# A change to a kernel

A Trainium2 kernel in raw Bass. Each change is traced through the code before it is run; then its result is given, and at the end why.

## The inputs

From the reference program:

~~~python
D_MODEL = 1024
BATCH = 1
SEQ = 256
DEPTH = 1
PLE_DIM = 256
CONV_WIDTH = D_MODEL // 2
CONV_HEADS = 8
CONV_K = 3
SGU_WIDTH = D_MODEL // 2
SGU_HEADS = 8
SGU_HEAD_DIM = SGU_WIDTH // SGU_HEADS
CHUNK = 128
MIX_WIDTH = CONV_WIDTH + SGU_WIDTH
IN_PROJ_WIDTH = 3 * CONV_WIDTH + 2 * SGU_WIDTH
N_GROUPS = 4
EXPERTS_PER_GROUP = 8
TOP_K_INNER = 2
D_EXPERT = D_MODEL // 2
EPS = 1e-6
CHUNK_2 = 64
CONV_DIM = D_MODEL // 2
CONV_WIDTH_2 = 31
N_HEADS = 8
HEAD_DIM = 64
ATT_DIM = N_HEADS * HEAD_DIM
QBLOCK = 128
D_FF = ((8 * D_MODEL + 3 * 256 - 1) // (3 * 256)) * 256
IN_COLS = 2 * CONV_DIM + 3 * ATT_DIM + 2 * D_MODEL
_drawn_inputs = setup_inputs
def setup_inputs(seed=0):
    out = dict(first_inputs(seed))
    for name, value in second_inputs(seed + 1).items():
        if name != "x":
            out[name + "_2"] = value
    return out
def setup_inputs(seed=0):
    import zlib
    import numpy as np
    out = dict(_drawn_inputs(seed))
    spreads = {}
    factors = {'b_group': 2.791,
     'b_router': 3.754,
     'g_ple': 6.17,
     'conv_ln_b_2': 5.093,
     'b_conv_branch_2': 2.992}
    for name, (base, spread) in spreads.items():
        noise = np.random.default_rng([zlib.crc32(name.encode()), seed]).standard_normal(out[name].shape)
        drawn = base * np.exp(spread * noise) if base else spread * noise
        out[name] = __import__('jax').numpy.asarray(drawn.astype(out[name].dtype))
    for name, factor in factors.items():
        out[name] = (out[name] * factor).astype(out[name].dtype)
    return out
~~~

## The kernel

This version passes the check below. Parts that the changes do not touch are left out, as marked.

~~~python
from contextlib import ExitStack
import numpy as np
import concourse.bass as bass
from concourse import mybir
F32 = mybir.dt.float32
R32 = mybir.dt.float32r
I32 = mybir.dt.int32
ALU = mybir.AluOpType
ACT = mybir.ActivationFunctionType
AX = mybir.AxisListType.X
M, ADD, SUB, MAX = ALU.mult, ALU.add, ALU.subtract, ALU.max
T = 256
D = 1024
# ... lines 14 to 27 stand in the diff
               ("pre2", 8), ("dw_w", 124), ("dw_b", 4), ("ln_g", 4), ("ln_b", 4), ("b_cb", 8), ("post2", 8),
               ("fpre2", 8)):
    VEC[_n] = _at
    _at += _w
N_VEC = _at
def moe_order():
    return [(k, 2 * q + r) for q in range(NP) for k in "gud" for r in range(2)]
# ... lines 35 to 42 left out
class Sig:
    def __init__(self, sem, keys, base=0):
        self.sem, self.keys, self.base, self.done = sem, list(keys), base, 0
        self.n = {k: base + i + 1 for i, k in enumerate(self.keys)}
        self.earlier = None
        assert len(self.n) == len(self.keys)
    def then(self, keys):
        later = Sig(self.sem, keys, self.base + len(self.keys))
        later.earlier = self
        return later
    def at(self, *key):
        return self.sem, self.n[key if len(key) != 1 else key[0]]
    def up(self, *key):
        key = key if len(key) != 1 else key[0]
        assert self.earlier is None or self.earlier.done == len(self.earlier.keys), (key, self.earlier.keys)
        assert self.done < len(self.keys) and self.keys[self.done] == key, (key, self.keys[self.done:self.done + 1])
        self.done += 1
        return self.sem, 1
class Chain:
    def __init__(self, sem):
        self.sem, self.n = sem, 0
    def up(self):
        self.n += 1
        return self.sem, 1
    def at(self):
        return self.sem, self.n
def build(nc, dr, out_ap):
    ctx = ExitStack()
    with ctx:
        def sem(name):
            return ctx.enter_context(nc.semaphore(name))
        def sig(name, keys):
            return Sig(sem(name), keys)
        ring = ctx.enter_context(nc.sbuf_tensor("ring", [128, RING, SLOT], F32))
        ring_at = nc.sbuf_base - 4 * RING * SLOT
# ... lines 78 to 83 stand in the diff
        NAR = 22528
        arena = ctx.enter_context(nc.sbuf_tensor("arena", [128, NAR], F32))
        arena_at = nc.sbuf_base - 4 * NAR
        ps = [ctx.enter_context(nc.psum_tensor(f"ps{i}", [128, 512], F32)) for i in range(8)]
        def A(at, *shape):
            n = 1
            for s in shape:
                n *= s
            assert at + n <= NAR, (at, n)
            v = arena[:, at:at + n]
            if len(shape) == 2:
                v = v.rearrange("p (a b) -> p a b", a=shape[0])
            elif len(shape) == 3:
                v = v.rearrange("p (a b c) -> p a b c", a=shape[0], b=shape[1])
            return v
        def rounded(name, at, *shape):
            return nc.alloc_sbuf_tensor_at(name, [128, *shape], R32, offset=arena_at + 4 * at)
        ident = cst[:, C_ID:C_ID + 128]
        U = cst[:, C_U:C_U + 128]
        tri = cst[:, C_TRI:C_TRI + 128]
# ... lines 104 to 109 stand in the diff
        order = stream()
        index = {k: i for i, k in enumerate(order)}
        moe_at = {k: i for i, k in enumerate(moe_order())}
        ring_sem = [sem(f"ring{i}") for i in range(10)]
        s_half = sem("half")
# ... lines 115 to 123 left out
        def slot(*key):
            return view(place[index[key]][0])
        def loaded(*key):
            k, n = place[index[key]]
            return ring_sem[k], 16 * n
# ... lines 129 to 173 left out
        gu = sig("gu", [(q, k) for q in range(NP) for k in "gu"])
# ... lines 175 to 185 left out
        def split_hi(e, n):
            for i in range(split_to["act"], min(n, len(pieces))):
# ... lines 188 to 190 left out
                elif j == 0:
                    e.wait_ge(*loaded(name, m))
# ... lines 193 to 197 left out
                e.activation(wh(i), raw_piece(i), ACT.Copy).then_inc(*hi.up(i))
            split_to["act"] = max(split_to["act"], min(n, len(pieces)))
        def split_lo(e, n):
            for i in range(split_to["dve"], min(n, len(pieces))):
                e.wait_ge(*hi.at(i))
                e.tensor_tensor(wl(i), raw_piece(i), wh(i), SUB).then_inc(*lo.up(i))
            split_to["dve"] = max(split_to["dve"], min(n, len(pieces)))
        def mm(e, o, l, r, first, final):
            return e.matmul(o, l, r, start=first, stop=final, skip_group_check=True)
        def three(e, out, name, n, j, xh, xl, ready=None, cn=8, sub=None):
# ... lines 208 to 218 left out
            k.then_inc(*proj.up(name, n, j if sub is None else 2 * j + sub))
# ... lines 220 to 236 left out
        def mean(e, out, src, w, ready, key):
            n = len(ready)
            for c in range(n):
                e.wait_ge(*ready[c])
                k = mm(e, out, w, src[:, c, :], c == 0, c == n - 1)
            k.then_inc(*means.up(key))
        means = sig("means", ["r1", "r3", "r4", "r5", "mu", "var", "r6", "r7"])
        roots = sig("roots", ["r1", "rt", "vv", "r2", "r3", "r4", "r45", "rs", "r6", "r7", "o0", "o1"])
        recips = sig("recips", ["r1", "rt", "vv", "r2", "r3", "r4", "r45", "rs", "r6", "r7", "o0", "o1"])
        def root(e, key, dst, src):
            e.activation(dst, src, ACT.Sqrt, bias=eps[:, 0:1]).then_inc(*roots.up(key))
# ... lines 248 to 261 stand in the diff
        Z = A(o + 2048, 4, 258)
        CR = A(o + 3080, 4, 256)
# ... lines 264 to 270 stand in the diff
        MIXH, MIXL = rounded("mix_h", 6144, 8, 256), rounded("mix_l", 4096, 8, 256)
        LB = SM[:, 0:36]
        RT, VS, VM, VV, R2 = (SM[:, x:x + 2] for x in (40, 42, 44, 46, 48))
        R2P = SM[:, 704:708].rearrange("p (n i) -> p n i", n=2)
        wsv = WS[:, 0:4, :].rearrange("p a (h t) -> p (a h) t", h=2)
# ... lines 276 to 279 left out
        u_ = sig("u", range(4))
# ... lines 281 to 284 left out
        cgate = sig("cgate", range(4))
        zx = sig("zx", range(4))
        conv = sig("conv", range(4))
        sgu = sig("sgu", range(4))
        mixed = sig("mixed", range(4))
        mix_h = xg_h.then([4, 5, 6, 7, 0, 1, 2, 3])
        bgate = sig("bgate", range(4))
        mix = xg.then([4, 5, 6, 7, 0, 1, 2, 3])
        wrg = sig("wrg", range(8))
        x1 = sig("x1", [(0, 0), (0, 1), (1, 0), (1, 1)])
        turned = sig("turned", range(4))
# ... lines 296 to 301 stand in the diff
        def mixer_pe(e):
            for j in range(4):
                three(e, ps[3 + j][:, 0:256], "in1", 0, j, XGH, XGL, xg if j == 0 else None)
# ... lines 305 to 316 left out
            for j in range(4):
                e.wait_ge(*u_.at(j))
# ... lines 319 to 321 left out
            for j in range(4):
                b = 3 + j
                e.wait_ge(*zx.at(j))
# ... lines 325 to 329 left out
                k.then_inc(*sgu.up(j))
            for j in range(4):
                e.wait_ge(*cgate.at(j))
                three(e, ps[CB[j]][:, 0:256], "in1", 4, j, XGH, XGL)
        def out1_pe(e):
# ... lines 335 to 337 left out
            def turn(n):
                e.wait_ge(*x1.at(n, 1))
                for q in (2 * n, 2 * n + 1):
                    e.wait_ge(*mixed.at(q))
                    for cc in range(2):
                        for i in range(2):
                            k = e.transpose(ps[3 + q][:, (cc * 2 + i) * 128:(cc * 2 + i) * 128 + 128],
                                            XK[:, i, (2 * q + cc) * 128:(2 * q + cc) * 128 + 128], ident)
                    k.then_inc(*turned.up(q))
# ... lines 347 to 363 left out
        def mixer_dve(e):
# ... lines 365 to 400 left out
            for j in range(4):
                e.wait_ge(*proj.at("in1", 2, j))
                e.tensor_tensor(CR[:, j, :], ps[CB[j]][:, 0:256], R2B, M).then_inc(*cgate.up(j))
                split_lo(e, j + 15)
            for j in range(4):
                z = Z[:, j, 2:258]
                e.wait_ge(*proj.at("in1", 3, j))
                e.wait_ge(*cgate.at(j))
                e.tensor_tensor(z, ps[3 + j][:, 0:256], CR[:, j, :], M).then_inc(*zx.up(j))
                e.wait_ge(*zx.at(j))
                e.tensor_scalar(CR[:, j, :], z, vcol("w_conv", 8 + j), None, M).then_inc(*vc.up())
                for k in (1, 0):
                    e.wait_ge(*vc.at())
                    e.scalar_tensor_tensor(out=CR[:, j, :], in0=Z[:, j, k:k + 256], scalar=vcol("w_conv", 4 * k + j),
                                           in1=CR[:, j, :], op0=M, op1=ADD).then_inc(*vc.up())
                e.wait_ge(*vc.at())
                e.tensor_tensor(CR[:, j, :], CR[:, j, :], R1B, M).then_inc(*conv.up(j))
                split_lo(e, j + 19)
            e.wait_ge(l_bb, 32)
            for j in range(4):
                mj = Z[:, j, 2:258]
                mx = mj.rearrange("p (i t) -> p i t", i=2)
                e.wait_ge(*sgu.at(j))
                e.wait_ge(*conv.at(j))
                e.scalar_tensor_tensor(out=mx[:, 0, :], in0=ps[3 + j][:, 0:128], scalar=vcol("g_sgu", j),
                                       in1=BB[:, j, :], op0=M, op1=ADD).then_inc(*vc.up())
                e.scalar_tensor_tensor(out=mx[:, 1, :], in0=ps[3 + j][:, 128:256], scalar=vcol("g_sgu", j),
                                       in1=BB[:, j, :], op0=M, op1=ADD).then_inc(*vc.up())
# ... lines 429 to 431 left out
            for j in range(4):
                e.wait_ge(*mix_h.at(4 + j))
                e.tensor_tensor(MIXL[:, 4 + j, :], Z[:, j, 2:258], MIXH[:, 4 + j, :], SUB).then_inc(*mix.up(4 + j))
            for j in range(4):
# ... lines 436 to 438 left out
                e.tensor_tensor(MIXL[:, j, :], CR[:, j, :], MIXH[:, j, :], SUB).then_inc(*mix.up(j))
# ... lines 440 to 443 left out
        def out1_dve(e):
            e.wait_ge(l_wr, 16)
            for c in range(8):
                e.tensor_scalar(wr[:, c, :], wr[:, c, :], vcol("g_ffn", c), None, M).then_inc(*wrg.up(c))
            def part(n, i):
                x = XK[:, i, n * 512:n * 512 + 512]
                e.wait_ge(*proj.at("out1", n, i))
                e.tensor_tensor(x, x, ps[CB[2 * n + i]][:, :], ADD).then_inc(*x1.up(n, i))
            def copied(q):
                e.wait_ge(*turned.at(q))
# ... lines 454 to 456 left out
            part(0, 0)
            part(0, 1)
            part(1, 0)
# ... lines 460 to 465 stand in the diff
        r2sum = sig("r2sum", [0])
        def mixer_act(e):
            e.preload_act_table_set("sqrt_and_others")
            e.wait_ge(l_xT, 16)
            e.wait_ge(l_vec, 16)
            for c in range(8):
                e.activation(XGH[:, c, :], XT[:, c, :], ACT.Copy, scale=vcol("g_mix", c)).then_inc(*xg_h.up(c))
# ... lines 473 to 478 left out
            for i in range(2):
                if i:
                    e.wait_ge(*ac.at())
                e.activation(VG.rearrange("p a b -> p (a b)"), XK[:, i, :], ACT.Square, scale=1.0 / 32,
                             accum_out=RT[:, i:i + 1]).then_inc(*ac.up())
            e.wait_ge(*ac.at())
            root(e, "rt", RT, RT)
            for j in range(4):
                e.wait_ge(*u_.at(j))
                e.activation(UG[:, j, :], UG[:, j, :], ACT.Gelu_apprx_tanh).then_inc(*gelu_u.up(j))
            split_hi(e, 12)
            e.wait_ge(*recips.at("rt"))
# ... lines 491 to 502 left out
            for j in range(4):
                e.wait_ge(*mixed.at(j))
                e.activation(MIXH[:, 4 + j, :], Z[:, j, 2:258], ACT.Copy).then_inc(*mix_h.up(4 + j))
            for j in range(4):
                e.wait_ge(*bgate.at(j))
                e.activation(MIXH[:, j, :], CR[:, j, :], ACT.Copy).then_inc(*mix_h.up(j))
                split_hi(e, j + 23)
        def out1_act(e):
            def copied(q):
                e.wait_ge(*turned.at(q))
                e.activation(XT[:, 2 * q:2 * q + 2, :].rearrange("p a b -> p (a b)"), ps[3 + q][:, :],
                             ACT.Copy).then_inc(*xT1_a.up(q))
            def squares(n):
                for i in range(2):
                    e.wait_ge(*x1.at(n, i))
                    if n or i:
                        e.wait_ge(*s2.at(n, 0) if i else s2.at(n - 1, 1))
                    e.activation(CR[:, 0:2, :].rearrange("p a b -> p (a b)"), XK[:, i, n * 512:n * 512 + 512],
                                 ACT.Square, scale=1.0 / 32, accum_out=R2P[:, n, i:i + 1]).then_inc(*s2.up(n, i))
            split_hi(e, FIRST)
# ... lines 523 to 528 stand in the diff
            root(e, "r2", R2, R2)
        def mixer_pool(e):
# ... lines 531 to 536 left out
        at = [50]
        def small(n):
            v = SM[:, at[0]:at[0] + n]
            at[0] += n
            assert at[0] <= 704
            return v
# ... lines 543 to 550 left out
        v1, oh1, e1min = small(2), two(8), small(2)
        e2 = two(8)
        v2, oh2, e2min = small(2), two(8), small(2)
        dv, ex = small(2), small(2)
        inb = two(8)
        mask = small(64).rearrange("p (i g e) -> p i g e", i=2, g=4)
        mk = mask.rearrange("p i g e -> p i (g e)")
        pos = two(32)
        cm = small(1)
# ... lines 560 to 571 stand in the diff
        logit = sig("logit", range(2))
        def route_pe(e):
            e.wait_ge(*masked.at(0))
            mm(e, ps[3][:, 0:32], U, mk[:, 0, :], True, True)
            mm(e, ps[3][:, 32:64], U, mk[:, 1, :], True, False)
            mm(e, ps[3][:, 32:64], one, mk[:, 0, :], False, True)
            mm(e, ps[3][:, 64:96], one, mk[:, 0, :], True, False)
            mm(e, ps[3][:, 64:96], one, mk[:, 1, :], False, True).then_inc(*counted.up(0))
        def route_act(e):
            e.preload_act_table_set("exp_and_others")
            e.wait_ge(*gmax.at("neg"))
# ... lines 583 to 593 stand in the diff
                e.tensor_reduce(mx, src, AX, ALU.max).then_inc(*vc.up())
                e.wait_ge(*vc.at())
                e.tensor_tensor(eq, src, mx.unsqueeze(2).to_broadcast([128, 2, n]), ALU.is_equal).then_inc(*vc.up())
# ... lines 597 to 601 left out
                e.tensor_tensor(eq, i8, mn.unsqueeze(2).to_broadcast([128, 2, n]), ALU.is_equal).then_inc(*vc.up())
            e.wait_ge(*lg.at(0))
            e.wait_ge(l_lb, 16)
            e.wait_ge(*recips.at("r2"))
            for i in range(2):
                e.scalar_tensor_tensor(out=LG[:, i, :], in0=ps[3 + i][:, 0:36], scalar=R2[:, i:i + 1], in1=LB, op0=M,
                                       op1=ADD).then_inc(*logit.up(i))
            e.wait_ge(l_cst, 16)
            e.wait_ge(*logit.at(1))
# ... lines 611 to 617 left out
            for i in range(2):
                e.tensor_reduce(es[:, i, :], em[:, i].rearrange("p g e -> p e g"), AX, ADD).then_inc(*vc.up())
# ... lines 620 to 622 left out
            e.scalar_tensor_tensor(out=e2, in0=oh1, scalar=-1e30, in1=es, op0=M, op1=ADD).then_inc(*vc.up())
            e.wait_ge(*vc.at())
            first_max(e2, 8, v2, oh2, e2min)
            e.tensor_tensor(dv, v2, v1, SUB).then_inc(*gap.up(0))
            e.wait_ge(*vc.at())
            e.tensor_tensor(inb, oh1, oh2, ADD).then_inc(*vc.up())
            e.wait_ge(*vc.at())
            for i in range(2):
# ... lines 631 to 636 stand in the diff
                                   op0=ADD, op1=M).then_inc(*vc.up())
            e.wait_ge(*vc.at())
            e.tensor_scalar(pos, pos, -1.0, None, ADD).then_inc(*slots.up(0))
            e.tensor_reduce(cm, ps[3][:, 64:96], AX, ALU.max).then_inc(*vc.up())
            e.wait_ge(*vc.at())
            e.tensor_scalar(flag[:], cm, float(CAP), None, ALU.is_gt).then_inc(*flagged.up(0))
        def combine_dve(e):
            e.wait_ge(*egap.at(0))
            e.tensor_scalar(den, ex, 1.0, None, ADD).then_inc(*vc.up())
# ... lines 646 to 656 left out
            for i in range(2):
                e.scalar_tensor_tensor(out=inn[:, i, :], in0=oh2[:, i, :], scalar=w2[:, i:i + 1], in1=inn[:, i, :],
                                       op0=M, op1=ADD).then_inc(*vc.up())
            e.wait_ge(*vc.at())
            for i in range(2):
# ... lines 662 to 752 stand in the diff
                    for f in range(4):
                        for r in range(2):
# ... lines 755 to 783 stand in the diff
                    for y in range(2):
                        for c in range(2):
                            k = mm(e, ps[PB[h]][:, y * 256:y * 256 + 256],
# ... lines 787 to 838 stand in the diff
                        e.wait_ge(*acc.at(q - 1, z))
# ... lines 840 to 869 stand in the diff
                        e.wait_ge(*ppm.at(h))
# ... lines 871 to 893 stand in the diff
        WD = A(6144 + 1024, 4, 128)
# ... lines 895 to 901 stand in the diff
        ov_gu = sig("ov_gu", [(x, j, z) for x in range(NE) for j in range(4) for z in range(2)])
        ov_s = sig("ov_s", [(x, j) for x in range(NE) for j in range(4)])
        ov_h = sig("ov_h", [(x, j, k) for x in range(NE) for j in range(4) for k in range(2)])
        ov_d = sig("ov_d", [(x, j) for x in range(NE) for j in range(8)])
        ov_y = sig("ov_y", [(x, j) for x in range(NE) for j in range(8)])
        def over(e, body):
            e.wait_ge(*flagged.at(0))
            e.wait_ge(*acc.at(NP - 1, 3))
            v = e.value_load(flag[0:1, 0:1], min_val=0, max_val=1)
            with e.If(v > 0):
# ... lines 912 to 922 stand in the diff
                k = e.transpose(ps[0][0:32, i * 128:i * 128 + 128], CO[:, i, :], ident)
            k.then_inc(*ov_x.up("co"))
            e.wait_ge(*ov_in.at("co"))
            for x in range(NE):
                if x:
                    e.wait_ge(*ov_h.at(x - 1, 3, 1))
                mm(e, ps[1][:, 0:256], ident[0:32, x:x + 1].to_broadcast([32, 128]), COT[0:32, :], True,
                   True).then_inc(*ov_b.up(x))
                for j in range(4):
                    if j:
                        e.wait_ge(*ov_h.at(x, j - 1, 1))
                    for z, key in enumerate("gu"):
                        e.wait_ge(ov_l[key], 16 * (4 * x + j + 1))
# ... lines 936 to 939 left out
                for j in range(8):
# ... lines 941 to 943 left out
                    elif x:
                        e.wait_ge(*ov_y.at(x - 1, 7))
                    for f in range(4):
# ... lines 947 to 952 stand in the diff
            e.tensor_scalar(CO, pos, float(CAP) - 0.5, None, ALU.is_ge).then_inc(*ov_in.up("cut"))
            e.wait_ge(*ov_in.at("cut"))
            e.tensor_tensor(CO, CO, cb, M).then_inc(*ov_in.up("kept"))
            e.wait_ge(*ov_x.at("co"))
            e.tensor_copy(COT[0:32, :], ps[0][0:32, 0:256]).then_inc(*ov_in.up("co"))
            for x in range(NE):
# ... lines 959 to 967 left out
                for j in range(8):
# ... lines 969 to 971 left out
                    e.tensor_tensor(XT[:, j, :], XT[:, j, :], ps[4][:, 0:256], ADD).then_inc(*ov_y.up(x, j))
        def over_act(e):
            for x in range(NE):
                for j in range(4):
                    for z, key in enumerate("gu"):
                        src = dr["moe"][moe_at[key, x]].rearrange("p (c n) -> p c n", c=8)[:, :, j * 128:j * 128 + 128]
                        if j:
# ... lines 979 to 984 stand in the diff
                        e.wait_ge(*ov_h.at(x, j - 1, 1))
                    elif x:
                        e.wait_ge(*ov_h.at(x - 1, 3, 1))
                    e.activation(OS, ps[2][:, 0:256], ACT.Silu).then_inc(*ov_s.up(x, j))
# ... lines 989 to 1026 left out
        def ple_pe(e):
            for j in range(8):
# ... lines 1029 to 1033 left out
                if j >= 4:
                    if j == 4:
                        e.wait_ge(*recips.at("r3"))
# ... lines 1037 to 1041 left out
        def ple_act_2(e):
            for c in range(8):
                if c % 2 == 0:
                    e.wait_ge(*acc.at(NP - 1, c // 2))
# ... lines 1046 to 1076 left out
        def ple_dve_2(e):
# ... lines 1078 to 1082 left out
            def scale(j):
# ... lines 1084 to 1087 left out
            def add(j):
                e.wait_ge(*gate.at(j))
                e.wait_ge(*pp.at(j // 2))
                e.tensor_tensor(TM[:, j % 4, :], TM[:, j % 4, :], PP[:, j, :], M).then_inc(*gated.up(j))
                e.wait_ge(*gated.at(j))
                e.tensor_tensor(XT[:, j, :], XT[:, j, :], TM[:, j % 4, :], ADD).then_inc(*x3.up(j))
                e.wait_ge(*x3.at(j))
                e.tensor_scalar(XN[:, j, :], XT[:, j, :], vcol("g_final", j), None, M).then_inc(*xn.up(j))
# ... lines 1096 to 1498 left out
        up = mg_l.then(range(8))
# ... lines 1500 to 1574 left out
        bank = {u: n % 7 for n, u in enumerate(uses)}
        before = {u: uses[n - 7] if n >= 7 else None for n, u in enumerate(uses)}
# ... lines 1577 to 1809 left out
def _layout(i):
# ... lines 1811 to 1818 left out
    pp = i["w_ple_proj"][0]
# ... lines 1820 to 1848 left out
    r["vec"] = np.ascontiguousarray(np.concatenate(v, 1))
    c = np.zeros((128, N_CST), np.float32)
    k = np.arange(128)
    c[:, C_ID:C_ID + 128] = np.eye(128)
    c[:, C_U:C_U + 128] = k[:, None] < k[None]
    c[:, C_TRI:C_TRI + 128] = k[:, None] >= k[None]
    nmd = np.where(k[:, None] < k[None], 0.0, -1e30)
    c[:, C_NM:C_NM + 128] = nmd
# ... lines 1857 to 1862 stand in the diff
    import concourse.bacc as bacc
    from concourse.bass_utils import run_bass_kernel_spmd
    nc = bacc.Bacc("TRN2", target_bir_lowering=False, num_devices=1, dynamic_dma_scratch_size=128)
# ... lines 1866 to 1874 left out
~~~

## The check

Each version is built for the chip and then run in the instruction-level simulator with its race detector on. The run must end, and the outputs must be finite and agree with the reference within bounds. A version can fail by a data race, a semaphore race, a deadlock, NaN or inf, wrong values, a read of memory that it has not written, or a refusal by the build. The simulator fills memory that was never written with NaN and refuses most reads of bytes that still belong to an earlier tile.

## Change 1, to the kernel above

~~~diff
--- before.py
+++ after.py
@@ -14,14 +14,15 @@
 NE = 32
 CAP = 64
 NP = NE // 2
+NQ = NE // 4
 EPS = 1e-6
 RING = 8
 N0 = 7
 N1 = N0 + 97
 SLOTS = ([0, 1, 2, 3, 8, 0, 1], [2, 3, 8, 0, 1, 9, 5, 7, 4, 6], [2, 3, 0, 1])
 SLOT = 4096
-C_ID, C_U, C_TRI, C_NM, C_IOTA, C_IX = 0, 128, 256, 384, 768, 832
-N_CST = 840
+C_ID, C_U, C_TRI, C_NM, C_IOTA, C_IX, C_SLOT = 0, 128, 256, 384, 768, 832, 840
+N_CST = 841
 VEC = {}
 _at = 0
 for _n, _w in (("g_mix", 8), ("w_conv", 12), ("g_sgu", 4), ("g_ffn", 8), ("g_ple", 8), ("g_final", 8),
@@ -78,6 +79,7 @@
         cst = ctx.enter_context(nc.sbuf_tensor("cst", [128, N_CST], F32))
         vec = ctx.enter_context(nc.sbuf_tensor("vec", [128, N_VEC], F32))
         wr = ctx.enter_context(nc.sbuf_tensor("wr", [128, 8, 36], F32))
+        SCT = nc.alloc_sbuf_tensor_at("sct", [128, 256], R32, offset=nc.sbuf_base - 4 * 8 * 36)
         ones = ctx.enter_context(nc.sbuf_tensor("ones", [128, 3, 128], F32))
         flag = ctx.enter_context(nc.sbuf_tensor("flag", [128, 1], I32))
         eps = ctx.enter_context(nc.sbuf_tensor("eps", [128, 1], F32))
@@ -104,6 +106,7 @@
         nm = cst[:, C_NM:C_NM + 384]
         iota = cst[:, C_IOTA:C_IOTA + CAP]
         ix8 = cst[:, C_IX:C_IX + 8]
+        place_of = cst[:, C_SLOT:C_SLOT + 1]
         one, inv1024, inv512 = ones[:, 0, :], ones[:, 1, :], ones[:, 2, :]
         def vcol(name, i):
             return vec[:, VEC[name] + i:VEC[name] + i + 1]
@@ -248,14 +251,15 @@
         def recip(e, key, dst):
             e.wait_ge(*roots.at(key))
             e.reciprocal(dst, dst).then_inc(*recips.up(key))
-        vc, ac, gc = Chain(sem("dve_steps")), Chain(sem("act_steps")), Chain(sem("pool_steps"))
+        vc, ac = Chain(sem("dve_steps")), Chain(sem("act_steps"))
         l_xT, l_vec, l_xk, l_bb, l_ws, l_cst, l_wr, l_pT, l_lb, l_gb = (
             sem("l_" + n) for n in ("xT", "vec", "xk", "bb", "ws", "cst", "wr", "pT", "lb", "gb"))
         s_out = sem("s_out")
         XT = A(0, 8, 256)
         XK = A(2048, 2, 1024)
         SQ0 = A(6144, 8, 256)
-        PP = A(8192, 8, 256)
+        WS = A(8192, 8, 256)
+        PP = A(4096, 8, 256)
         o = 12288
         VG = A(o, 2, 512)
         UG = A(o + 1024, 4, 256)
@@ -264,7 +268,6 @@
         BB = A(o + 4104, 4, 128)
         PT = A(o + 4864, 2, 256)
         SM = A(o + 5384, 720)
-        WS = PP
         R2B = A(9216, 256)
         R1B = A(9472, 256)
         XGH, XGL = rounded("in_h", 10240, 8, 256), rounded("in_l", 0, 8, 256)
@@ -296,6 +299,21 @@
         xT1_v, xT1_a = sig("xT1_v", [0, 2]), sig("xT1_a", [1, 3])
         s2 = sig("x1_squares", [(n, i) for n in range(2) for i in range(2)])
         lg = sig("lg", [0])
+        X1H, X1L = rounded("x1_h", 8192, 2, 1024), rounded("x1_l", 2048, 2, 1024)
+        x1_h = sig("x1_h", [(n, i) for n in range(2) for i in range(2)])
+        x1_l = sig("x1_l", [(n, i) for n in range(2) for i in range(2)])
+        def x1_hi(e, n):
+            for i in range(2):
+                e.wait_ge(*x1.at(n, i))
+                e.activation(X1H[:, i, n * 512:n * 512 + 512], XK[:, i, n * 512:n * 512 + 512],
+                             ACT.Copy).then_inc(*x1_h.up(n, i))
+        def x1_lo(e, n):
+            e.wait_ge(*turned.at(2 * n + 1))
+            for i in range(2):
+                e.wait_ge(*s2.at(n, i))
+                e.wait_ge(*x1_h.at(n, i))
+                e.tensor_tensor(X1L[:, i, n * 512:n * 512 + 512], XK[:, i, n * 512:n * 512 + 512],
+                                X1H[:, i, n * 512:n * 512 + 512], SUB).then_inc(*x1_l.up(n, i))
         def xT1(q):
             return xT1_a.at(q) if q % 2 else xT1_v.at(q)
         CB = [0, 1, 2, 7]
@@ -460,6 +478,7 @@
             copied(0)
             part(1, 1)
             copied(2)
+            x1_lo(e, 0)
             e.wait_ge(*s2.at(1, 1))
             e.tensor_tensor(R2, R2P[:, 0, :], R2P[:, 1, :], ADD).then_inc(*r2sum.up(0))
             recip(e, "r2", R2)
@@ -523,6 +542,7 @@
             copied(1)
             e.wait_ge(*mix.at(3))
             squares(0)
+            x1_hi(e, 0)
             copied(3)
             squares(1)
             e.wait_ge(*r2sum.at(0))
@@ -560,12 +580,12 @@
         comb = small(64).rearrange("p (i g e) -> p i g e", i=2, g=4)
         cb = comb.rearrange("p i g e -> p i (g e)")
         den, w1, w2, inn = small(2), small(2), small(2), two(8)
-        X1H = A(4096, 2, 1024)
+        RW = small(4).rearrange("p (k n) -> p k n", k=2)
+        GW = small(128).rearrange("p (i e n) -> p i e n", i=2, e=NE)
         gmax = sig("gmax", ["neg"])
         gexp = sig("gexp", range(2))
         gap = sig("gap", [0])
         egap = sig("egap", [0])
-        x1h_ = sig("x1h", range(2))
         masked = sig("masked", [0])
         counted = sig("counted", [0])
         flagged = sig("flagged", [0])
@@ -583,11 +603,9 @@
             for i in range(2):
                 e.activation(gex[:, i, :], GL[:, i, :], ACT.Exp, bias=ngm[:, i:i + 1],
                              accum_out=gs[:, i:i + 1]).then_inc(*gexp.up(i))
+            x1_hi(e, 1)
             e.wait_ge(*gap.at(0))
             e.activation(ex, dv, ACT.Exp).then_inc(*egap.up(0))
-            e.wait_ge(*recips.at("r2"))
-            for i in range(2):
-                e.activation(X1H[:, i, :], XK[:, i, :], ACT.Copy, scale=R2[:, i:i + 1]).then_inc(*x1h_.up(i))
         def route_dve(e):
             def first_max(src, n, mx, eq, mn):
                 i8 = ix8[:, 0:n].unsqueeze(1).to_broadcast([128, 2, n])
@@ -631,6 +649,7 @@
                 k = e.tensor_tensor(mask[:, i], inb[:, i, :].unsqueeze(1).to_broadcast([128, 4, 8]),
                                     goh[:, i, :].unsqueeze(2).to_broadcast([128, 4, 8]), M)
             k.then_inc(*masked.up(0))
+            x1_lo(e, 1)
             e.wait_ge(*counted.at(0))
             e.wait_ge(*masked.at(0))
             e.scalar_tensor_tensor(out=pos, in0=ps[3][:, 0:64].rearrange("p (i e) -> p i e", i=2), scalar=1.0, in1=mk,
@@ -662,91 +681,134 @@
                 k = e.tensor_tensor(comb[:, i], inn[:, i, :].unsqueeze(1).to_broadcast([128, 4, 8]),
                                     goh[:, i, :].unsqueeze(2).to_broadcast([128, 4, 8]), M)
             k.then_inc(*combined.up(0))
+            e.wait_ge(*combined.at(0))
+            for i in range(2):
+                e.tensor_scalar(GW[:, i, :, 1], cb[:, i, :], R2[:, i:i + 1], None, M)
+                k = e.tensor_scalar(GW[:, i, :, 0], cb[:, i, :], 0.0, R2[:, i:i + 1], M, ADD)
+            k.then_inc(*weights.up(0))
         m = o + 2048
-        YS = A(2048, 1024)
-        SB = [A(m + 256 * k, 2, 2, CAP) for k in range(2)]
-        SC = A(m + 512, 2, 2, CAP)
-        SCT = [A(x, 256) for x in (m + 768, m + 1024, 3072)]
-        SG = A(m + 1280, 512)
-        HD = A(m + 1792, 512)
-        HT = A(m + 2304, 4, 128)
-        HC = [A(6144 + 1024 * k, 8, 2 * CAP) for k in range(2)]
+        SB = rounded("sb", m, 2, 256)
+        SBF = SB[:, :, :].bitcast(F32).rearrange("p i (e s) -> p i e s", e=4)
+        HD = A(m + 512, 512)
+        HT = A(m + 1024, 4, 128)
+        YH, YL = rounded("y_h", m + 1536, 512), rounded("y_l", m + 2048, 512)
+        POT = A(m + 2560, 256)
+        HC = A(6144, 8, 4 * CAP)
         assert m + 2816 <= o + 4864
         slots = sig("slots", [0])
         combined = sig("combined", [0])
-        picked = sig("picked", range(NP))
-        weighed = sig("weighed", range(NP))
-        gat = sig("gat", [(q, z) for q in range(NP) for z in range(2)])
-        hc_ = sig("hc", [(q, z) for q in range(NP) for z in range(2)])
-        b4_pe = [("sc", 0), ("sc", 1), ("h", 0)]
-        for q in range(1, NP):
-            b4_pe += ([("sc", q + 1)] if q < NP - 1 else []) + [("h", q)]
-        ctr = sig("ctr", b4_pe)
-        b4 = sig("b4", b4_pe)
+        weights = conv.then([0])
+        pos_t = sig("pos_t", ["turned"])
+        pot = sig("pot", [0])
+        picked = u_.then(range(NQ))
+        gat = sig("gat", [(g, k) for g in range(NQ) for k in range(4)])
+        hc_ = sig("hc", [(g, k) for g in range(NQ) for k in range(4)])
+        spread = sgu.then(range(NP))
+        wm = sig("wm", range(NP))
+        sct = zx.then(range(NP))
+        rw = cgate.then(range(NP))
+        ctr = sig("ctr", range(NP))
+        b4 = sig("b4", range(NP))
         silu = sig("silu", range(NP))
         hid = sig("hid", range(NP))
-        ys = sig("ys", [(q, n) for q in range(NP) for n in range(2)])
+        yh = sig("yh", [(q, n) for q in range(NP) for n in range(2)])
+        yl = sig("yl", [(q, n) for q in range(NP) for n in range(2)])
         scat = sig("scat", [(q, z) for q in range(NP) for z in range(4)])
         acc = sig("acc", [(q, z) for q in range(NP) for z in range(4)])
         pp = sig("pp", range(4))
         PB = (7, 2, 3, 7)
         ZB = [7, 5, 6, 7]
-        def after_b4(e, *key):
-            i = b4_pe.index(key)
-            if i:
-                e.wait_ge(*b4.at(*b4_pe[i - 1]))
         def moe_pe(e):
-            def gather(q):
-                e.wait_ge(*picked.at(q))
-                if q == 0:
-                    e.wait_ge(*x1h_.at(1))
-                for z in range(2):
-                    if q == 0 and z == 1:
+            def gather(g):
+                e.wait_ge(*picked.at(g))
+                if g == 0:
+                    e.wait_ge(*x1_l.at(1, 1))
+                for k in range(4):
+                    if g == 0 and k == 1:
                         e.wait_ge(*slots.at(0))
                         e.wait_ge(*flagged.at(0))
-                    if q == 3:
-                        e.wait_ge(*pp.at(1 + z))
-                    elif q:
-                        e.wait_ge(*hc_.at(q - 1, z))
-                    for c in range(4):
+                    if g == 2 and k < 2:
+                        e.wait_ge(*pp.at(1 + k))
+                    elif k >= 2:
+                        e.wait_ge(*hc_.at(g, k - 2))
+                    elif g:
+                        e.wait_ge(*hc_.at(g - 1, k + 2))
+                    if g and k == 1:
+                        e.wait_ge(*sct.at(2 * g - 1))
+                        e.wait_ge(*rw.at(2 * g))
+                    for y in range(2):
+                        c = 2 * k + y
                         for i in range(2):
-                            k = mm(e, ps[2 + z][:, c * 128:c * 128 + 128],
-                                   X1H[:, i, (4 * z + c) * 128:(4 * z + c) * 128 + 128],
-                                   SB[q % 2][:, i].rearrange("p e s -> p (e s)"), i == 0, i == 1)
-                    k.then_inc(*gat.up(q, z))
-            def turn(q):
-                e.wait_ge(*weighed.at(q))
-                after_b4(e, "sc", q)
+                            for v in (X1H, X1L):
+                                z = mm(e, ps[2 + k % 2][:, y * 256:y * 256 + 256], v[:, i, c * 128:c * 128 + 128], SB[:, i, :],
+                                       i == 0 and v is X1H, i == 1 and v is X1L)
+                    z.then_inc(*gat.up(g, k))
+            def turn_places():
+                e.wait_ge(*slots.at(0))
+                e.wait_ge(*logit.at(1))
                 for i in range(2):
-                    k = e.transpose(ps[4][:, i * 128:i * 128 + 128], SC[:, i].rearrange("p e s -> p (e s)"), ident)
-                k.then_inc(*ctr.up("sc", q))
-            def gate_up(q):
-                hc = HC[q % 2]
-                e.wait_ge(*hc_.at(q, 1))
-                for bk, key in ((0, "g"), (1, "u")):
-                    wv = [slot(key, 2 * q + r).rearrange("p (c n) -> p c n", c=8) for r in range(2)]
-                    e.wait_ge(*loaded(key, 2 * q))
-                    e.wait_ge(*loaded(key, 2 * q + 1))
+                    k = e.transpose(ps[4][0:32, i * 128:i * 128 + 128], pos[:, i, :], ident)
+                k.then_inc(*pos_t.up("turned"))
+            def weigh(q):
+                bk, at = (1, 0) if q == 0 else (3, 256)
+                if q == 0:
+                    e.wait_ge(*weights.at(0))
+                for r in range(2):
+                    for i in range(2):
+                        k = mm(e, ps[bk][64 * r:64 * r + 64, at:at + 2], SBF[:, i, 2 * (q % 2) + r, :],
+                               GW[:, i, 2 * q + r, :], i == 0, i == 1)
+                k.then_inc(*wm.up(q))
+            def places(q):
+                if q == 0:
+                    e.wait_ge(*pot.at(0))
+                    e.wait_ge(*hc_.at(0, 3))
+                elif q == 2:
+                    e.wait_ge(*pp.at(2))
+                else:
+                    e.wait_ge(*sct.at(q - 1))
+                    e.wait_ge(*rw.at(q))
+                    if q % 2 == 0:
+                        e.wait_ge(*hc_.at(q // 2, 3))
+                for r in range(2):
+                    x = 2 * q + r
+                    k = mm(e, ps[3][64 * r:64 * r + 64, 0:256], ident[0:NE, x:x + 1].to_broadcast([NE, CAP]), POT[0:NE, :], True,
+                           True)
+                k.then_inc(*spread.up(q))
+                if q + 1 < NP:
+                    if q % 2:
+                        e.wait_ge(*picked.at((q + 1) // 2))
+                    weigh(q + 1)
+            def half(q, key):
+                bk = "gu".index(key)
+                wv = [slot(key, 2 * q + r).rearrange("p (c n) -> p c n", c=8) for r in range(2)]
+                e.wait_ge(*loaded(key, 2 * q))
+                e.wait_ge(*loaded(key, 2 * q + 1))
+                if bk == 0:
+                    e.wait_ge(*hc_.at(q // 2, 0))
                     if q:
-                        e.wait_ge(*(hid if bk else silu).at(q - 1))
-                    for c in range(8):
-                        for r in range(2):
-                            k = mm(e, ps[bk][64 * r:64 * r + 64, :], hc[:, c, 64 * r:64 * r + 64], wv[r][:, c, :],
-                                   c == 0, c == 7)
-                    k.then_inc(*gu.up(q, key))
-                    if key == "g" and 1 <= q < NP - 1:
-                        turn(q + 1)
+                        e.wait_ge(*silu.at(q - 1))
+                elif q:
+                    e.wait_ge(*hid.at(q - 1))
+                else:
+                    e.wait_ge(*rw.at(0))
+                for c in range(8):
+                    if bk == 0 and c % 2 == 0:
+                        e.wait_ge(*hc_.at(q // 2, c // 2))
+                    for r in range(2):
+                        x = CAP * (2 * (q % 2) + r)
+                        k = mm(e, ps[bk][64 * r:64 * r + 64, :], HC[:, c, x:x + CAP], wv[r][:, c, :], c == 0, c == 7)
+                k.then_inc(*gu.up(q, key))
             def down_turn(q):
                 e.wait_ge(*hid.at(q))
-                after_b4(e, "h", q)
+                e.wait_ge(*(b4.at(q - 1) if q else pot.at(0)))
                 for f in range(4):
                     k = e.transpose(ps[4][:, f * 128:f * 128 + 128], HD[:, f * 128:f * 128 + 128], ident)
-                k.then_inc(*ctr.up("h", q))
+                k.then_inc(*ctr.up(q))
             def down(q):
                 wv = [slot("d", 2 * q + r).rearrange("p (c n) -> p c n", c=4) for r in range(2)]
                 e.wait_ge(*loaded("d", 2 * q))
                 e.wait_ge(*loaded("d", 2 * q + 1))
-                e.wait_ge(*b4.at("h", q))
+                e.wait_ge(*b4.at(q))
                 for n in range(2):
                     if q:
                         e.wait_ge(*acc.at(q - 1, 1 + n))
@@ -755,29 +817,27 @@
                             k = mm(e, ps[5 + n][64 * r:64 * r + 64, :], HT[:, f, 64 * r:64 * r + 64],
                                    wv[r][:, f, n * 512:n * 512 + 512], f == 0, f == 3)
                     k.then_inc(*dn.up(q, n))
-            def scatter(q):
-                e.wait_ge(*b4.at("sc", q))
-                for z in range(4):
-                    if z % 2 == 0:
-                        e.wait_ge(*ys.at(q, z // 2))
-                    if z == 1:
-                        e.wait_ge(*ys.at(q, 0))
-                    if z == 0 and q == 1:
-                        e.wait_ge(*pp.at(3))
-                    elif z == 0 and q:
+            def scatter(q, n):
+                e.wait_ge(*sct.at(q))
+                e.wait_ge(*yl.at(q, n))
+                for z in (2 * n, 2 * n + 1):
+                    if z == 0 and q:
                         e.wait_ge(*acc.at(q - 1, 3))
                     if z == 3:
                         e.wait_ge(*acc.at(q, 0))
+                        if q == 1:
+                            e.wait_ge(*pp.at(3))
                     for y in range(2):
-                        k = mm(e, ps[ZB[z]][:, y * 256:y * 256 + 256], YS[:, (2 * z + y) * 128:(2 * z + y) * 128 + 128],
-                               SCT[q % 3], True, True)
+                        f = (2 * z + y) * 128 - 512 * n
+                        mm(e, ps[ZB[z]][:, y * 256:y * 256 + 256], YH[:, f:f + 128], SCT[:, :], True, False)
+                        k = mm(e, ps[ZB[z]][:, y * 256:y * 256 + 256], YL[:, f:f + 128], SCT[:, :], False, True)
                     k.then_inc(*scat.up(q, z))
             def project_p():
                 w = slot("pproj", 0).rearrange("p (c n) -> p c n", c=4)
                 e.wait_ge(*loaded("pproj", 0))
                 e.wait_ge(l_pT, 16)
-                e.wait_ge(*acc.at(0, 3))
-                e.wait_ge(*hc_.at(2, 1))
+                e.wait_ge(*acc.at(1, 0))
+                e.wait_ge(*hc_.at(1, 3))
                 for h in range(4):
                     if h == 3:
                         e.wait_ge(*pp.at(0))
@@ -787,52 +847,65 @@
                                    w[:, c, (2 * h + y) * 128:(2 * h + y) * 128 + 128], PT[:, c, :], c == 0, c == 1)
                     k.then_inc(*ppm.up(h))
             gather(0)
+            turn_places()
             for q in range(NP):
                 if q == 2:
                     project_p()
-                gate_up(q)
+                half(q, "g")
                 if q == 0:
-                    turn(0)
-                    turn(1)
+                    weigh(0)
+                half(q, "u")
                 if q:
-                    scatter(q - 1)
+                    scatter(q - 1, 1)
                 down_turn(q)
-                if q + 1 < NP:
-                    gather(q + 1)
+                places(q)
+                if q % 2 and q + 1 < NP:
+                    gather((q + 1) // 2)
                 down(q)
-            scatter(NP - 1)
+                scatter(q, 0)
+            scatter(NP - 1, 1)
         def moe_dve(e):
-            def pick(q):
+            def pick(g):
+                if g:
+                    e.wait_ge(*gat.at(g - 1, 3))
+                    e.wait_ge(*wm.at(2 * g - 1))
+                for i in range(2):
+                    k = e.tensor_tensor(SB[:, i, :].rearrange("p (e s) -> p e s", e=4),
+                                        iota.unsqueeze(1).to_broadcast([128, 4, CAP]),
+                                        pos[:, i, 4 * g:4 * g + 4].unsqueeze(2).to_broadcast([128, 4, CAP]), ALU.is_equal)
+                k.then_inc(*picked.up(g))
+            def gathered(g):
+                if g:
+                    e.wait_ge(*gu.at(2 * g - 1, "u"))
+                for k in range(4):
+                    gain = vec[:, VEC["g_ffn"] + 2 * k:VEC["g_ffn"] + 2 * k + 2].unsqueeze(2).to_broadcast([128, 2, 256])
+                    e.wait_ge(*gat.at(g, k))
+                    e.tensor_tensor(HC[:, 2 * k:2 * k + 2, :], ps[2 + k % 2][:, :].rearrange("p (c s) -> p c s", c=2),
+                                    gain, M).then_inc(*hc_.up(g, k))
+            def weighed(q):
+                e.wait_ge(*wm.at(q))
                 if q >= 2:
-                    e.wait_ge(*gat.at(q - 2, 1))
-                for i in range(2):
-                    k = e.tensor_tensor(SB[q % 2][:, i], iota.unsqueeze(1).to_broadcast([128, 2, CAP]),
-                                        pos[:, i, 2 * q:2 * q + 2].unsqueeze(2).to_broadcast([128, 2, CAP]), ALU.is_equal)
-                k.then_inc(*picked.up(q))
-            def weigh(q):
-                e.wait_ge(*picked.at(q))
+                    e.wait_ge(*silu.at(q - 2))
+                    e.wait_ge(*hid.at(q - 2))
+                bk, at = (1, 0) if q == 0 else (3, 256)
+                e.tensor_copy(RW[:, q % 2, :], ps[bk][:, at:at + 2]).then_inc(*rw.up(q))
+            def placed(q):
+                e.wait_ge(*spread.at(q))
                 if q:
-                    e.wait_ge(*ctr.at("sc", q - 1))
-                for i in range(2):
-                    k = e.tensor_tensor(SC[:, i], SB[q % 2][:, i],
-                                        cb[:, i, 2 * q:2 * q + 2].unsqueeze(2).to_broadcast([128, 2, CAP]), M)
-                k.then_inc(*weighed.up(q))
-            def gathered(q):
-                if q >= 2:
-                    e.wait_ge(*gu.at(q - 2, "u"))
-                for z in range(2):
-                    g = vec[:, VEC["g_ffn"] + 4 * z:VEC["g_ffn"] + 4 * z + 4].unsqueeze(2).to_broadcast([128, 4, 128])
-                    e.wait_ge(*gat.at(q, z))
-                    e.tensor_tensor(HC[q % 2][:, 4 * z:4 * z + 4, :], ps[2 + z][:, :].rearrange("p (c s) -> p c s", c=4),
-                                    g, M).then_inc(*hc_.up(q, z))
+                    e.wait_ge(*scat.at(q - 1, 3))
+                else:
+                    e.wait_ge(*lg.at(0))
+                e.tensor_scalar(SCT[:, :], ps[3][:, 0:256], place_of, None, ALU.is_equal).then_inc(*sct.up(q))
             def hidden(q):
                 e.wait_ge(*silu.at(q))
                 e.wait_ge(*gu.at(q, "u"))
-                if q:
-                    e.wait_ge(*ctr.at("h", q - 1))
-                e.tensor_tensor(HD, ps[1][:, :], SG, M).then_inc(*hid.up(q))
-            def add(q):
-                for z in range(4):
+                e.scalar_tensor_tensor(out=HD, in0=ps[1][:, :], scalar=RW[:, q % 2, 1:2], in1=HD, op0=M,
+                                       op1=M).then_inc(*hid.up(q))
+            def rest(q, n):
+                e.wait_ge(*yh.at(q, n))
+                e.tensor_tensor(YL[:, :], ps[5 + n][:, :], YH[:, :], SUB).then_inc(*yl.up(q, n))
+            def add(q, n):
+                for z in (2 * n, 2 * n + 1):
                     x = XT[:, 2 * z:2 * z + 2, :].rearrange("p a b -> p (a b)")
                     e.wait_ge(*scat.at(q, z))
                     if q:
@@ -840,30 +913,27 @@
                     e.tensor_tensor(x, x, ps[ZB[z]][:, :], ADD).then_inc(*acc.up(q, z))
             e.wait_ge(*slots.at(0))
             pick(0)
+            gathered(0)
             combine_dve(e)
-            e.wait_ge(*combined.at(0))
-            gathered(0)
+            e.wait_ge(*pos_t.at("turned"))
+            e.tensor_copy(POT[0:NE, :], ps[4][0:NE, 0:256]).then_inc(*pot.up(0))
+            weighed(0)
             for q in range(NP):
+                hidden(q)
+                if q:
+                    add(q - 1, 1)
+                placed(q)
                 if q + 1 < NP:
-                    pick(q + 1)
-                    if q:
-                        weigh(q + 1)
-                if q == 0:
-                    hidden(0)
-                    weigh(0)
-                    weigh(1)
-                else:
-                    hidden(q)
-                    add(q - 1)
-                if q + 1 < NP:
-                    gathered(q + 1)
-            add(NP - 1)
+                    weighed(q + 1)
+                if q % 2 == 0 and q + 2 < NP:
+                    pick(q // 2 + 1)
+                if q % 2 and q + 1 < NP:
+                    gathered((q + 1) // 2)
+                rest(q, 0)
+                add(q, 0)
+                rest(q, 1)
+            add(NP - 1, 1)
         def moe_act(e):
-            def turned_to(q):
-                if q >= 3:
-                    e.wait_ge(*scat.at(q - 3, 3))
-                e.wait_ge(*ctr.at("sc", q))
-                e.activation(SCT[q % 3], ps[4][:, 0:256], ACT.Copy).then_inc(*b4.up("sc", q))
             for q in range(NP):
                 if q == 2:
                     for h in range(4):
@@ -871,23 +941,21 @@
                         e.activation(PP[:, 2 * h:2 * h + 2, :].rearrange("p a b -> p (a b)"), ps[PB[h]][:, :],
                                      ACT.Copy).then_inc(*pp.up(h))
                 e.wait_ge(*gu.at(q, "g"))
+                e.wait_ge(*rw.at(q))
                 if q:
-                    e.wait_ge(*hid.at(q - 1))
-                e.activation(SG, ps[0][:, :], ACT.Silu).then_inc(*silu.up(q))
-                if 1 <= q < NP - 1:
-                    turned_to(q + 1)
-                if q == 0:
-                    turned_to(0)
-                    turned_to(1)
-                e.wait_ge(*ctr.at("h", q))
+                    e.wait_ge(*ctr.at(q - 1))
+                e.activation(HD, ps[0][:, :], ACT.Silu, scale=RW[:, q % 2, 0:1]).then_inc(*silu.up(q))
+                e.wait_ge(*ctr.at(q))
                 if q:
                     e.wait_ge(*dn.at(q - 1, 1))
-                e.activation(HT.rearrange("p a b -> p (a b)"), ps[4][:, :], ACT.Copy).then_inc(*b4.up("h", q))
-                if q:
-                    e.wait_ge(*scat.at(q - 1, 3))
+                e.activation(HT.rearrange("p a b -> p (a b)"), ps[4][:, :], ACT.Copy).then_inc(*b4.up(q))
                 for n in range(2):
                     e.wait_ge(*dn.at(q, n))
-                    e.activation(YS[:, n * 512:n * 512 + 512], ps[5 + n][:, :], ACT.Copy).then_inc(*ys.up(q, n))
+                    if n:
+                        e.wait_ge(*scat.at(q, 1))
+                    elif q:
+                        e.wait_ge(*scat.at(q - 1, 3))
+                    e.activation(YH[:, :], ps[5 + n][:, :], ACT.Copy).then_inc(*yh.up(q, n))
         HO = A(10240, 8, 256)
         WG = [A(2048 + 1024 * k, 8, 128) for k in range(2)]
         OH = A(6144, 4, 256)
@@ -895,7 +963,8 @@
         OS = A(6144 + 1536, 256)
         CO = A(o, 2, 32)
         COT = A(o + 64, 256)
-        ov_in = sig("ov_in", [("x", c) for c in range(8)] + ["cut", "kept", "co"])
+        X1F = A(8192, 2, 1024)
+        ov_in = sig("ov_in", ["sum", "rows"] + [("x", c) for c in range(8)] + ["cut", "kept", "co"])
         ov_x = sig("ov_x", [("x", c) for c in range(8)] + ["co"])
         ov_b = sig("ov_b", range(NE))
         ov_l = {"g": sem("ov_lg"), "u": sem("ov_lu"), "d": sem("ov_ld")}
@@ -912,11 +981,12 @@
                 body(e)
                 e.wait_ge(*ov_y.at(NE - 1, 7))
         def over_pe(e):
+            e.wait_ge(*ov_in.at("rows"))
             for c in range(8):
                 if c:
                     e.wait_ge(*ov_in.at("x", c - 1))
                 for i in range(2):
-                    k = e.transpose(ps[0][:, i * 128:i * 128 + 128], X1H[:, i, c * 128:c * 128 + 128], ident)
+                    k = e.transpose(ps[0][:, i * 128:i * 128 + 128], X1F[:, i, c * 128:c * 128 + 128], ident)
                 k.then_inc(*ov_x.up("x", c))
             e.wait_ge(*ov_in.at("kept"))
             for i in range(2):
@@ -947,6 +1017,11 @@
                         k = mm(e, ps[4][:, 0:256], WD[:, f, :], OH[:, f, :], f == 0, f == 3)
                     k.then_inc(*ov_d.up(x, j))
         def over_dve(e):
+            e.tensor_tensor(X1F, X1H[:, :, :], X1L[:, :, :], ADD).then_inc(*ov_in.up("sum"))
+            e.wait_ge(*ov_in.at("sum"))
+            for i in range(2):
+                k = e.tensor_scalar(X1F[:, i, :], X1F[:, i, :], R2[:, i:i + 1], None, M)
+            k.then_inc(*ov_in.up("rows"))
             for c in range(8):
                 e.wait_ge(*ov_x.at("x", c))
                 e.tensor_scalar(HO[:, c, :], ps[0][:, 0:256], vcol("g_ffn", c), None, M).then_inc(*ov_in.up("x", c))
@@ -979,6 +1054,8 @@
                             e.wait_ge(*ov_gu.at(x, j - 1, 1))
                         elif x:
                             e.wait_ge(*ov_gu.at(x - 1, 3, 1))
+                        else:
+                            e.wait_ge(*ov_in.at("rows"))
                         e.dma_start(WG[z], src).then_inc(ov_l[key], 16)
                     e.wait_ge(*ov_gu.at(x, j, 0))
                     if j:
@@ -1857,6 +1934,7 @@
     c[:, C_NM + 256:C_NM + 384] = nmd
     c[:, C_IOTA:C_IOTA + CAP] = np.arange(CAP)
     c[:, C_IX:C_IX + 8] = np.arange(8) - 64.0
+    c[:, C_SLOT] = k % CAP
     r["cst"] = c
     return r
 def kernel(**inputs):
~~~

### Trace

1. The hunks, in order.
- Constants: `NQ` = 8; `C_SLOT` = 840, `N_CST` = 841.
- `SCT`: 256 R32 words laid over `wr`.
- `place_of`: one column of `cst`.
- `gc` goes. `WS` is its own name at 8192, and `PP` moves to 4096.
- `X1H` at 8192 and `X1L` at 2048 (over `XK`), with `x1_hi`, `x1_lo`, `x1_h`, `x1_l`.
- Calls to them are added in out1 and route, on ACT and DVE.
- `RW` and `GW` come from `small`; `GW` is filled by DVE after `combined`.
- The MoE buffers are re-laid, and many signals become `then` continuations.
- `moe_pe` now has `gather` per four experts, `turn_places`, `weigh`, `places`, `half` and a split `scatter`. `moe_dve` and `moe_act` match it.
- Overflow path: `X1F` and the `rows` wait. Host: `c[:, C_SLOT] = k % CAP`.

2. Space. `SCT` takes 1024 bytes and `wr` has 8*36*4 = 1152. From m: `SB` 0..512, `HD` ..1024, `HT` ..1536, `YH` ..2048, `YL` ..2560, `POT` ..2816, which meets the assert exactly. `SM` must stay at or under 704. The printed requests from `v1` onward sum to 423 words with `RW` and `GW`, so 50 + 423 = 473. Lines 543 to 550 are left out, leaving 231 words for them; the total cannot be formed.

3. Is `wr` still read when `SCT` is written? `placed(0)` waits `lg.at(0)`, the signal of the router logits. Later trips wait `scat.at(q - 1, 3)`. Closed.

4. `x1_lo` writes `X1L` over the same elements of `XK`. Readers of the x1 values in columns n*512.. are the transposes (`turned.at(2n+1)`), the squares (`s2.at(n, i)`) and the copy (`x1_h.at(n, i)`). All three are awaited. `X1H` overlies `WS`, `R2B` and `R1B`. ACT waits `x1`, which follows the out1 product and DVE's mixer work. Closed on the printed lines. New users of 4096..6144 inside ple are left out.

5. Semaphore continuations. `conv`, `zx`, `cgate` and their successors `weights`, `sct`, `rw` are raised on DVE; `sgu` and `spread` on PE. `up` asserts that the earlier list is done. The line raising `u_` is left out. No printed pair mixes engines.

6. Arithmetic. `GW[..., 0]` is cb*0 + R2, and `GW[..., 1]` is cb*R2. A selection matmul gives both for each slot. `Silu(scale=RW 0)` times ps[1] times `RW 1` gives silu(R2 g)*R2*u*comb, the right product on unscaled rows. An empty slot gets 0. `pos` = -1 or >= 64 matches no `k % 64`. Each half of the high/low split is multiplied by an exact 0/1 matrix. Values look right.

7. First trip for deadlock.
- PE: `gather(0)`, `turn_places`, g half, `weigh(0)` into ps[1] after `weights`, u half after `rw(0)`.
- DVE: `gathered(0)`, combine, `pot`, `weighed(0)`, `hidden(0)`. ACT's silu waits `rw(0)`.
- PE: `down_turn(0)`, `places(0)`, `weigh(1)`, `down(0)`, `scatter(0, 0)`.
- DVE: `placed(0)`, `weighed(1)`, `pick(1)`, `rest(0, 0)`, `add(0, 0)`, `rest(0, 1)`. ACT's second `YH` waits `scat(0, 1)`, which PE issues. No cycle.

8. Trips q = 1, 2. `gather(1)` waits `picked(1)`, raised in DVE's trip 0. At k = 1 it waits `sct(1)` and `rw(2)`, before `gathered(1)` in DVE order. `project_p` waits `acc(1, 0)` and `hc_(1, 3)`, both in DVE's trip 1. `scatter(1, 1)` waits `pp(3)` at z = 3, after `project_p` in PE order. ACT does its four copies at the start of trip 2. The last trip, q = 15, has no `weigh` or `gather`, and `scatter(15, 1)` ends it. Closed.

9. Buffer reuse. `HD`: silu(q) waits `ctr(q-1)`. `RW[q%2]`: `weighed(q)` waits `silu(q-2)` and `hid(q-2)`. `SB`: `pick(g)` waits `gat(g-1, 3)` and `wm(2g-1)`. `YL` is safe through `yh`, whose write waits for the previous scatter. `HC` waits `gu(2g-1, "u")`. Banks 5 and 6 wait `acc(q-1, 1+n)`; bank 7 alternates under `acc`. Closed.

10. Bank 3. `places(q)` writes ps[3][:, 0:256], its last matmul raising `spread.up(q)`. Then comes `if q % 2: e.wait_ge(*picked.at((q + 1) // 2))` and `weigh(q + 1)`, which writes ps[3][.., 256:258]. DVE's `placed(q)` waits `spread.at(q)` and reads `ps[3][:, 0:256]`. Does anything keep `weigh(q + 1)` off that read?

11. At q = 0, q % 2 is 0 and `weigh` waits only when its own argument is 0, so four matmuls follow with no wait. DVE has finished `hidden(0)`, since `down_turn(0)` waited `hid(0)`, so it stands at or near `spread(0)`. `weigh(1)` covers partitions 0..127 through r = 0, 1, hence all four quadrants of the bank DVE is reading.

12. At q = 1 the wait is `picked(1)`, raised in DVE's trip 0, before `placed(1)`. It orders nothing against this read. The same holds for every odd q below 15. `sct(q)`, which marks the end of the read, is awaited only in `places(q + 1)`, in `gather` at k = 1 and in `scatter`, all after the `weigh`.

13. Are disjoint columns enough? The Trainium skill (PSUM page) says a TensorE write and a VectorE access on one bank and quadrant at once collide even at disjoint columns, and that guards must go by bank and quadrant, not by address. `places(q)` itself waits `rw(q)`, a read of 256:258, before writing 0:256; the mirror guard is absent in front of `weigh`.

14. Remaining places. `ps[4]`: `turn_places` waits `logit(1)`, and `down_turn(0)` waits `pot`. `ps[1]`: the first u half waits `rw(0)`. `ps[2]`: waits on `hc_` or `pp`. The overflow path reads `X1F` after `rows`, and its loads into 2048.. wait `rows`. All are closed by bank.

15. Weighing. Reuse, arithmetic and progress all close on printed lines. One pair is unordered in each of 15 trips: PE's `weigh(q + 1)` against DVE's `placed(q)` in bank 3, first met at q = 0. The bytes are disjoint, so a byte-level test alone would let it by; the check counts a bank conflict as a race. The forecast is a data race on PSUM bank 3.

Verdict before the run: it fails with a data race (chance of passing: 36 in 100).

### Result

The version failed with a data race.

~~~text
PsumBankConflict: PSUM bank conflict (core 0): DVE READ(ps3) and the earlier PE WRITE(ps3) both use PSUM bank 3, partitions 0-31, and nothing orders them: the earlier instruction is PE instruction #667 and engine DVE is only synchronized with PE instructions through #665.
Prior Instruction I-919 :  PE Matmult out=[dt.float32@ps3_set+256:[[512, 64], [1, 2]]] in=[dt.float32@arena_set+18261:[[22528, 128], [1, 2]], dt.float32@sb_58_set+384:[[512, 128], [1, 64]]] start_tensor_calc=False stop_tensor_calc=True tile_size=(128, 64) tile_position=(0, 0) 
Current Instruction I-10589 : DVE TensorScalarPtr wait:S[lg]>=1 out=[dt.float32r@sct_49_set:[[256, 128], [1, 256]]] in=[dt.float32@ps3_set:[[512, 128], [1, 256]], dt.float32@cst_set+840:[[841, 128], [1, 1]]] op0=AluOpType.is_equal reverse0=False op1=AluOpType.bypass reverse1=False apply_transpose=False is_tensor_scalar_addr=False is_scalar_tensor_tensor=False is_tensor_tensor_scan=False negate_second_output=False  update:S[zx]++1
~~~

## Trying a fix

Step 11 found it: PE #667, the second accumulating matmul of `weigh(1)`, writes ps3+256 unordered against I-10589, DVE's `placed(0)` read; DVE is synchronized only through PE #665. `weigh(q + 1)` must first wait for `sct.at(q)`, which every q needs.

~~~diff
--- before.py
+++ after.py
@@ -778,4 +778,5 @@
                     if q % 2:
                         e.wait_ge(*picked.at((q + 1) // 2))
+                    e.wait_ge(*sct.at(q))
                     weigh(q + 1)
             def half(q, key):
~~~

`placed(q)` raises `sct(q)` when its bank 3 read ends, so the next weighing starts after it. DVE needs only `spread(q)` and, past the first trip, `scat(q - 1, 3)`; PE issues both before the new wait, and `weighed(q + 1)` follows `placed(q)`. No cycle arises and no space changes. The main risk is a fault hidden behind this first stop, in left-out lines or the values. Chance of passing: 71 in 100.

The patched version passed the check.

The run confirms that the race is gone and no second one shows; the patched version was not run on a chip. The wait cures the fault and gives up the overlap of `weigh(q + 1)` with the read in `placed(q)`. Two phrases are false: "which every q needs", since q = 15 has no next weighing, and "DVE needs only", since `placed(0)` also waits `lg.at(0)`, every trip first passes `hidden(q)`, and trips past the first also pass `add(q - 1, 1)`.

## Why change 1 failed

The rule, in the message and on the Trainium skill's PSUM page, is to order engines by bank and quadrant, even where columns are disjoint. Before the change the MoE loop's bank 3 writers, `gather` and `project_p`, waited for its earlier readers.

A chip would be harmed when the two overlap: the skill page gives `PSUM_COLLISION`, status 1004, and wrong data for colliding reads. The failing version was not run on a chip either.

The trace in hindsight. Steps 10 to 12 decided it, and the bank rule cited in step 13 is confirmed.

Step 13 is false in part: "`places(q)` itself waits `rw(q)`". In the failing code q = 0 waits `pot` and `hc_.at(0, 3)`, and q = 2 waits only `pp.at(2)`. The `rw.at(2)` wait comes earlier, in `gather(1)` at k = 1, and `rw(0)` marks a read of bank 1. The list of waits in step 12 is loose at q = 1: `places(2)` does not wait `sct(1)`, and `gather(1)` at k = 1 does, still after the `weigh`. The finding does not depend on either.

The recounts hold: 423, 473 and 231 words (with `two(n)` taken as 2n words, its definition left out), and 15 trips. Steps 2, 4 and 5 leaned on left-out lines. The patched version passes with the `SM` layout, the `X1H`/`X1L` placement and the continued signals unchanged.

To carry over. When two engines access the same PSUM bank and quadrant, check that the later access is ordered after the end of the earlier one, whether they read or write. The signal that lets the first access start does not give that order, nor do disjoint columns.
